# A change to a kernel

A Trainium2 kernel in Tile for eight cores. Each change is traced through the code before it is run; then its result is given, and at the end why.

## The inputs

From the reference program:

~~~python
D_MODEL = 1024
BATCH = 1
SEQ = 1024
DEPTH = 1
GRID_W = 64
HG_HEADS = 4
HG_DK = 128
HG_DV = 128
HG_W = HG_HEADS * HG_DK
HG_CHUNK = 64
AT_HEADS = 8
AT_KV_HEADS = 2
AT_GROUP = AT_HEADS // AT_KV_HEADS
AT_HD = 64
AT_W = AT_HEADS * AT_HD
AT_KV_W = AT_KV_HEADS * AT_HD
Q_BLOCK = 128
ROPE_THETA = 10000.0
ROPE_AXIS_DIM = AT_HD // 2
D_FF = 2816
CONV_W = 3
EPS = 1e-6
IN_SIZES = (HG_W, HG_W, HG_W, HG_W, HG_W,
            AT_W, AT_KV_W, AT_KV_W,
            D_MODEL, D_MODEL)
D_IN = int(sum(IN_SIZES))
IN_SPLITS = tuple(int(v) for v in np.cumsum(IN_SIZES)[:-1])
kernel_name = "hybrid_hgrn2_gqa2drope_convffn_encoder"
_first_inputs = setup_float32
_narrow_inputs = setup_float32
~~~

The reference program's inputs, by name, type and shape, before any split over the cores:

~~~text
x: bfloat16 [1, 1024, 1024]
norm1_g: bfloat16 [1, 1024]
w_in: bfloat16 [1, 1024, 5376]
hg_lb_fwd: bfloat16 [2, 512]
hg_lb_bwd: bfloat16 [2, 512]
hg_onorm_g: bfloat16 [1, 128]
q_norm_g: bfloat16 [1, 64]
k_norm_g: bfloat16 [1, 64]
w_branch_a: bfloat16 [1, 512, 1024]
w_branch_b: bfloat16 [1, 512, 1024]
w_out: bfloat16 [1, 1024, 1024]
norm2_g: bfloat16 [1, 1024]
w_up: bfloat16 [1, 1024, 5632]
conv_w: bfloat16 [1, 3, 5632]
conv_b: bfloat16 [1, 5632]
w_down: bfloat16 [1, 2816, 1024]
~~~

## The kernel

This version passes the check below.

~~~python
from contextlib import ExitStack
from itertools import cycle
import ml_dtypes
import numpy as np
import concourse.bass as bass
from concourse import mybir
from concourse.replica_groups import get_cc_xor_peer_info
BF = mybir.dt.bfloat16
FH = mybir.dt.float16
F32 = mybir.dt.float32
U8 = mybir.dt.uint8
AF = mybir.ActivationFunctionType
OP = mybir.AluOpType
AX = mybir.AxisListType
EPS = 1e-6
GROUPS = [list(range(8))]
def input_shard_spec():
    return {}
def _tables():
    bf = ml_dtypes.bfloat16
    eye = np.eye(128, dtype=np.float32)
    perm = np.stack([eye, eye[::-1]]).astype(bf)
    pos = np.arange(1024)
    inv = 10000.0 ** (-np.arange(0, 32, 2, dtype=np.float32) / 32.0)
    trig = []
    for d in range(2):
        t = pos if d == 0 else 1023 - pos
        cols = []
        for p in (t // 64, t % 64):
            ang = p.astype(np.float32)[:, None] * inv[None, :]
            cols.append((np.cos(ang), np.sin(ang)))
        cos, sin = (np.concatenate([cols[0][j], cols[1][j]], axis=1) for j in range(2))
        cs = np.stack([cos, sin], axis=1)
        trig.append(cs.reshape(8, 128, 64).transpose(1, 0, 2).reshape(128, 512))
    trig = np.stack(trig).astype(np.float16)
    hm = np.ones((8, 130), np.float32)
    hm[0, 0] = 0
    hm[7, 129] = 0
    core = np.concatenate([hm, (np.arange(8) % 2)[:, None].astype(np.float32)], axis=1).astype(bf)
    p = np.arange(128)
    amask = ((p[:, None] <= p[None, :]) & (p[:, None] // 64 == p[None, :] // 64)).astype(np.uint8)
    return perm, trig, core, amask
def kernel(tc, ins, outs):
    nc = tc.nc
    out = outs[0]
    pid = nc.partition_id()
    dirv = pid % 2
    head = pid // 2
    kvh = pid // 4
    perm_np, trig_np, core_np, amask_np = _tables()
    perm_d = nc.inline_tensor(perm_np, "c_perm")
    trig_d = nc.inline_tensor(trig_np, "c_trig")
    core_d = nc.inline_tensor(core_np, "c_core")
    amask_d = nc.inline_tensor(amask_np, "c_amask")
    x = ins["x"][0]
    w_in = ins["w_in"][0]
    w_up = ins["w_up"][0]
    w_down = ins["w_down"][0]
    V, S, G, T, Y = nc.vector, nc.scalar, nc.gpsimd, nc.tensor, nc.sync
    with ExitStack() as es:
        P = es.enter_context(tc.sbuf_pool(name="P", bufs=1))
        W = es.enter_context(tc.sbuf_pool(name="W", bufs=10))
        PS = es.enter_context(tc.psum_pool(name="PS", bufs=1))
        NB = {"s1": 2, "s2": 2, "pv": 1, "b1": 2, "gx": 1}
        def bank(shape, name="pb", tag="b1"):
            return PS.tile(shape, F32, name=name, tag=tag, bufs=NB[tag])
        esA = ExitStack()
        A = esA.enter_context(tc.sbuf_pool(name="A", bufs=1))
        esX = ExitStack()
        X = esX.enter_context(tc.sbuf_pool(name="X", bufs=1))
        perm = P.tile([128, 128], BF, name="perm")
        ident = P.tile([128, 128], BF, name="ident")
        G.dma_start(out=perm[:], in_=perm_d[bass.ds(dirv, 1), :, :].rearrange("a p f -> p (a f)"))
        nident = P.tile([128, 128], BF, name="nident")
        xall = X.tile([128, 8, 1024], BF, name="xall")
        xt = [xall[:, i, :] for i in range(8)]
        mypos = (dirv * (15 - 2 * pid) + pid) % 8
        win = X.tile([128, 8, 576], BF, name="win")
        def xload(i):
            Y.dma_start(out=xt[i][:], in_=x[bass.ds((dirv * (7 - 2 * i) + i) * 128, 128), :])
        def wcols(dst0, off, n):
            Y.dma_start(out=win[:, :, dst0:dst0 + n],
                        in_=w_in[:, bass.ds(off, n)].rearrange("(k p) c -> p k c", p=128))
        for i in range(4):
            xload(i)
        wcols(0, 1024 + dirv * 512 + head * 128, 128)
        wcols(256, 2560 + pid * 64, 64)
        wcols(320, 3072 + kvh * 64, 64)
        wcols(384, 512 + head * 128, 128)
        wcols(512, 3200 + kvh * 64, 64)
        xload(4)
        xload(5)
        xh = X.tile([2, 1024], BF, name="xh")
        Y.dma_start(out=xh[0:1, :], in_=x[bass.ds((pid * 128 + 1023) % 1024, 1), :])
        Y.dma_start(out=xh[1:2, :], in_=x[bass.ds((pid * 128 + 128) % 1024, 1), :])
        wcols(128, head * 128, 128)
        xload(6)
        xload(7)
        vrow = P.tile([128, 3, 128], BF, name="vrow")
        V.memset(vrow[0:32, 0, :], 0.0)
        epsc = P.tile([128, 1], F32, name="epsc")
        V.memset(epsc[:], EPS)
        S.preload_act_table_set("natural_log_exp_and_others")
        S.dma_start(out=vrow[0:8, 0, :], in_=ins["norm1_g"][0].rearrange("(r f) -> r f", f=128))
        S.dma_start(out=ident[:], in_=perm_d[0])
        G.dma_start(out=vrow[16:18, 0, :], in_=ins["hg_lb_fwd"][:, bass.ds(head * 128, 128)])
        G.dma_start(out=vrow[18:20, 0, :], in_=ins["hg_lb_bwd"][:, bass.ds(head * 128, 128)])
        G.dma_start(out=vrow[20:21, 0, :], in_=ins["hg_onorm_g"][:, :])
        G.dma_start(out=vrow[8:16, 0, :], in_=ins["norm2_g"][0].rearrange("(r f) -> r f", f=128))
        gqk = P.tile([128, 2, 64], BF, name="gqk")
        G.dma_start(out=gqk[:, 0, :], in_=ins["q_norm_g"][0:1, :].to_broadcast([128, 64]))
        G.dma_start(out=gqk[:, 1, :], in_=ins["k_norm_g"][0:1, :].to_broadcast([128, 64]))
        trig = A.tile([128, 8, 2, 32], FH, name="trig")
        G.dma_start(out=trig[:], in_=trig_d[bass.ds(dirv, 1), :, :].rearrange("a p (t c d) -> p (a t) c d", t=8, c=2))
        corec = P.tile([128, 131], BF, name="corec")
        G.dma_start(out=corec[:], in_=core_d[bass.ds(pid, 1), :].to_broadcast([128, 131]))
        amask = P.tile([128, 128], U8, name="amask")
        G.dma_start(out=amask[:], in_=amask_d[:, :])
        G.dma_start(out=vrow[0:44, 1, :], in_=ins["conv_w"][0, 0].rearrange("(r f) -> r f", f=128))
        G.dma_start(out=vrow[44:88, 1, :], in_=ins["conv_w"][0, 1].rearrange("(r f) -> r f", f=128))
        G.dma_start(out=vrow[0:44, 2, :], in_=ins["conv_w"][0, 2].rearrange("(r f) -> r f", f=128))
        G.dma_start(out=vrow[44:88, 2, :], in_=ins["conv_b"][0].rearrange("(r f) -> r f", f=128))
        def wtile():
            return W.tile([128, 4096], BF, name="wt", tag="wt")
        gp = []
        for i in range(5):
            t = wtile()
            tv = t[:].rearrange("p (k c) -> p k c", k=8)
            c0 = (2048, 4352, 4864, 3328, 3840)[i]
            Y.dma_start(out=tv, in_=w_in[:, c0:c0 + 512].rearrange("(k p) c -> p k c", p=128))
            gp.append(tv)
        wa = wtile()[:].rearrange("p (k c) -> p k c", k=4)
        Y.dma_start(out=wa, in_=ins["w_branch_a"][0].rearrange("(k p) c -> p k c", p=128))
        wb = wtile()[:].rearrange("p (k c) -> p k c", k=4)
        Y.dma_start(out=wb, in_=ins["w_branch_b"][0].rearrange("(k p) c -> p k c", p=128))
        wo = []
        for o in range(2):
            t = wtile()[:].rearrange("p (k c) -> p k c", k=4)
            Y.dma_start(out=t, in_=ins["w_out"][0][o * 512:(o + 1) * 512, :].rearrange("(k p) c -> p k c", p=128))
            wo.append(t)
        wu, wd = [None] * 11, [None] * 6
        def load_up(i, t, mid=None):
            t = t.rearrange("p (k g c) -> p k g c", k=8, g=2)
            for g in range(2):
                if g and mid:
                    mid()
                c0 = g * 2816 + i * 256
                Y.dma_start(out=t[:, :, g, :], in_=w_up[:, c0:c0 + 256].rearrange("(k p) c -> p k c", p=128))
            wu[i] = t
        def load_down(i, t):
            n = 4 if i < 5 else 2
            t = t.rearrange("p (k c) -> p k c", k=4)
            Y.dma_start(out=t[:, 0:n], in_=w_down[i * 512:i * 512 + n * 128, :].rearrange("(k p) c -> p k c", p=128))
            wd[i] = t
        ffn_order = []
        for i in range(6):
            ffn_order += [(load_up, 2 * i)] + ([(load_up, 2 * i + 1)] if i < 5 else []) + [(load_down, i)]
        onesm = P.tile([128, 128], BF, name="onesm")
        G.memset(onesm[:], 1.0 / 1024)
        onesh = P.tile([128, 128], BF, name="onesh")
        G.memset(onesh[:], 1.0 / 128)
        rmask = A.tile([128, 1024], BF, name="rmask")
        G.memset(rmask[:], 1.0)
        G.memset(rmask[:].rearrange("p (n c) -> p n c", c=64)[:, :, 0:1], 0.0)
        def rsqrt(dst, src, scale=1.0):
            S.activation(dst, src, AF.Ln, scale=scale, bias=epsc[:])
            S.activation(dst, dst, AF.Exp, scale=-0.5)
        uT = P.tile([128, 8, 1024], FH, name="uT", tag="uT")
        stat = A.tile([128, 16], F32, name="stat")
        permr = A.tile([128, 8, 128], FH, name="permr")
        vec = P.tile([128, 24], F32, name="vec")
        g1c, g2c, onc = vec[:, 0:8], vec[:, 8:16], vec[:, 20:21]
        corf = P.tile([128, 131], F32, name="corf")
        hmask, dflag = corf[:, 0:130], corf[:, 130:131]
        lbd = P.tile([128, 8], F32, name="lbd")
        lb, omlb, nomlb = lbd[:, 4:5], lbd[:, 5:6], lbd[:, 6:7]
        sg = A.tile([128, 1024], F32, name="sg", tag="sg")
        qh = A.tile([128, 1024], BF, name="qh")
        tok = A.tile([128, 8, 384], FH, name="tok")
        G.memset(tok[:, :, 320:384], 1.0)
        def sq_act(i):
            jk = A.tile([128, 1024], BF, name="jka", tag="ep")
            S.activation(jk[:], xt[i][:], AF.Square, scale=1.0 / 32, accum_out=stat[:, i:i + 1])
        def sq_dve(i):
            jk = A.tile([128, 1024], BF, name="jkv", tag="en")
            V.scalar_tensor_tensor(out=jk[:], in0=xt[i][:], scalar=1.0 / 1024, in1=xt[i][:],
                                   op0=OP.mult, op1=OP.mult, accum_out=stat[:, i:i + 1])
        def rs(p):
            i = p * 2
            rsqrt(stat[:, 8 + i:10 + i], stat[:, i:i + 2])
            for ii in (i, i + 1):
                V.tensor_scalar(out=permr[:, ii, :], in0=perm[:], scalar1=stat[:, 8 + ii:9 + ii], scalar2=None, op0=OP.mult)
        def tr(p, mid=None):
            for k2 in range(4):
                pt = bank([128, 2, 256], "tps", "s1" if k2 % 2 else "s2")
                for kk_ in range(2):
                    k = k2 * 2 + kk_
                    for q in range(2):
                        T.matmul(pt[:, kk_, q * 128:(q + 1) * 128], lhsT=xt[p * 2 + q][:, k * 128:(k + 1) * 128],
                                 rhs=permr[:, p * 2 + q, :], start=True, stop=True)
                for kk_ in range(2):
                    k = k2 * 2 + kk_
                    dst = uT[:, k, p * 256:(p + 1) * 256]
                    if k2 % 2 == 0:
                        S.activation(dst, pt[:, kk_, :], AF.Copy, scale=g1c[:, k:k + 1])
                    else:
                        V.tensor_scalar(out=dst, in0=pt[:, kk_, :], scalar1=g1c[:, k:k + 1], scalar2=None, op0=OP.mult)
                if k2 == 1 and mid:
                    mid()
        def tokproj(i):
            pp = bank([128, 320], "pp")
            for k in range(8):
                T.matmul(pp[:], lhsT=uT[:, k, i * 128:(i + 1) * 128], rhs=win[:, k, 256:576], start=(k == 0), stop=(k == 7))
            S.activation(tok[:, i, 0:320], pp[:], AF.Copy)
        def projp(pf, p, w0):
            for k in range(8):
                T.matmul(pf[:, (p % 2) * 256:(p % 2 + 1) * 256], lhsT=win[:, k, w0:w0 + 128], rhs=uT[:, k, p * 256:(p + 1) * 256],
                         start=(k == 0), stop=(k == 7))
        def sigmoid_exp(dst, src, tmp, scale=-1.0):
            S.activation(tmp, src, AF.Exp, scale=scale)
            S.activation(tmp, tmp, AF.Ln, bias=1.0)
            S.activation(dst, tmp, AF.Exp, scale=-1.0)
        gl = A.tile([128, 1024], F32, name="gl")
        xT = P.tile([128, 8, 130], BF, name="xT")
        uO = P.tile([128, 8, 130], FH, name="uO")
        ro = X.tile([128, 130], FH, name="ro")
        rsd = X.tile([128, 3], F32, name="rsd")
        rdiag = X.tile([128, 130], FH, name="rdiag")
        ones1 = X.tile([128, 128], FH, name="ones1")
        G.memset(ones1[:], 1.0)
        def own_rs():
            for j, pos in enumerate((mypos, (mypos + 7 + 2 * dirv) % 8, (mypos + 9 - 2 * dirv) % 8)):
                G.tensor_copy(out=rsd[:, j:j + 1], in_=stat[:, bass.ds(pos + 8, 1)])
            for j, c0, n, i0 in ((0, 1, 128, 0), (1, 0, 1, 127), (2, 129, 1, 0)):
                G.tensor_scalar(out=rdiag[:, c0:c0 + n], in0=ident[:, i0:i0 + n], scalar1=rsd[:, j:j + 1], scalar2=None, op0=OP.mult)
        cvec = P.tile([128, 176], F32, name="cvec")
        cwc = [cvec[:, 0:44], cvec[:, 44:88], cvec[:, 88:132]]
        cbc = cvec[:, 132:176]
        def own_tr(q):
            pt = bank([128, 4, 128], "xtp", "s2" if q else "s1")
            for j in range(4):
                k = q * 4 + j
                T.matmul(pt[:, j, :], lhsT=xall[:, bass.ds(mypos, 1), k * 128:(k + 1) * 128].rearrange("p a f -> p (a f)"), rhs=ident[:], start=True, stop=True)
            S.activation(xT[:, q * 4:q * 4 + 4, 1:129], pt[:], AF.Copy)
        def own_halo():
            pt = bank([128, 8, 2], "xhp", "b1")
            for k in range(8):
                T.matmul(pt[:, k, :], lhsT=xh[0:2, k * 128:(k + 1) * 128], rhs=ident[0:2, 0:2], start=True, stop=True)
            S.activation(xT[:, :, 0:130:129], pt[:], AF.Copy)
        cg = A.tile([128, 8, 2, 64], FH, name="cg")
        sgn = A.tile([128, 8, 2, 64], FH, name="sgn")
        ngqk = A.tile([128, 2, 64], BF, name="ngqk")
        G.tensor_scalar(out=ngqk[:], in0=gqk[:], scalar1=-1.0, scalar2=None, op0=OP.mult)
        for ax in range(2):
            for hh in range(2):
                d0 = ax * 32 + hh * 16
                s0 = ax * 32 + (1 - hh) * 16
                for dst, cs, g in ((cg, 0, gqk[:, :, d0:d0 + 16]), (sgn, 1, (gqk if hh else ngqk)[:, :, s0:s0 + 16])):
                    G.tensor_tensor(out=dst[:, :, :, d0:d0 + 16],
                                    in0=trig[:, :, cs:cs + 1, ax * 16:ax * 16 + 16].to_broadcast([128, 8, 2, 16]),
                                    in1=g.unsqueeze(1).to_broadcast([128, 8, 2, 16]), op=OP.mult)
        G.tensor_scalar(out=nident[:], in0=ident[:], scalar1=-1.0, scalar2=None, op0=OP.mult)
        qT = A.tile([128, 1024], FH, name="qT")
        kT = A.tile([128, 1024], FH, name="kT")
        G.memset(qT[64:128, :], 0.0)
        G.memset(kT[64:128, :], 0.0)
        G.memset(kT[64:65, :], 1.0)
        qk_t = {}
        def qk_sum(hf):
            qk = tok[:, hf * 4:hf * 4 + 4, 0:128]
            qsq = A.tile([128, 4, 128], BF, name="qsq", tag="qsq", bufs=1)
            V.tensor_tensor(out=qsq[:], in0=qk, in1=qk, op=OP.mult)
            qms = A.tile([128, 8], F32, name="qms", tag="qms", bufs=2)
            V.tensor_reduce(out=qms[:], in_=qsq[:].rearrange("p t (c d) -> p (t c) d", d=64), axis=AX.X, op=OP.add)
            qk_t[hf] = qms
        def qk_rms(hf):
            rsqrt(qk_t[hf][:], qk_t[hf][:], 1.0 / 64)
        def qk_rope(hf):
            ts = slice(hf * 4, hf * 4 + 4)
            qk = tok[:, ts, 0:128]
            qm2 = qk_t[hf][:].rearrange("p (t c) -> p t c", c=2)
            qn = A.tile([128, 4, 128], FH, name="qn", tag="qn", bufs=2)
            V.tensor_tensor(out=qn[:].rearrange("p t (c d) -> p t c d", d=64),
                            in0=qk.rearrange("p t (c d) -> p t c d", d=64),
                            in1=qm2.unsqueeze(3).to_broadcast([128, 4, 2, 64]), op=OP.mult)
            r1 = A.tile([128, 4, 128], FH, name="r1", tag="r1", bufs=1)
            V.tensor_tensor(out=r1[:], in0=qn[:], in1=cg[:, ts].rearrange("p t c d -> p t (c d)"), op=OP.mult)
            r2 = A.tile([128, 4, 128], FH, name="r2", tag="qsq", bufs=1)
            qn5 = qn[:].rearrange("p t (x h d) -> p (t x) h d", h=2, d=16)
            r25 = r2[:].rearrange("p t (x h d) -> p (t x) h d", h=2, d=16)
            sg5 = sgn[:, ts].rearrange("p t c (x h d) -> p (t c x) h d", h=2, d=16)
            for hh in range(2):
                V.tensor_tensor(out=r25[:, :, hh, :], in0=qn5[:, :, 1 - hh, :], in1=sg5[:, :, hh, :], op=OP.mult)
            qr = A.tile([128, 4, 128], FH, name="qr", tag="qn", bufs=2)
            V.tensor_tensor(out=qr[:], in0=r1[:], in1=r2[:], op=OP.add)
            qk_t[hf] = qr
        def qk_tr(hf):
            pt = bank([128, 512], "qkp", "s2")
            for j in range(4):
                T.matmul(pt[:, j * 128:(j + 1) * 128], lhsT=qk_t[hf][:, j, :], rhs=ident[:], start=True, stop=True)
            S.activation(kT[0:64, hf * 512:(hf + 1) * 512], pt[64:128, :], AF.Copy)
            S.activation(qT[0:64, hf * 512:(hf + 1) * 512], pt[0:64, :], AF.Copy, scale=0.125)
        kk = A.tile([128, 1024], BF, name="kk")
        bc = A.tile([128, 1024], F32, name="bc")
        b3 = bc[:].rearrange("p (n c) -> p n c", c=64)
        al = A.tile([128, 16], F32, name="al")
        kd = A.tile([128, 1024], BF, name="kd")
        qd = A.tile([128, 1024], BF, name="qd")
        graw = P.tile([128, 4, 130], BF, name="graw")
        gexg = P.tile([128, 8, 130], F32, name="gexg")
        gsig = P.tile([128, 20, 130], FH, name="gsig")
        og = P.tile([128, 4, 130], BF, name="og")
        nmx = A.tile([128, 2, 8], F32, name="nmx")
        kd2 = A.tile([128, 1024], BF, name="kd2")
        def smax(i, hf):
            ps = bank([128, 512], "smax", "s1")
            T.matmul(ps[:], lhsT=qT[:, i * 128:(i + 1) * 128],
                     rhs=kT[:, hf * 512:(hf + 1) * 512], start=True, stop=True)
            V.tensor_reduce(out=nmx[:, hf, i:i + 1], in_=ps[:], axis=AX.X, op=OP.max)
        def gate_units():
            n = 0
            for i in range(5):
                for c2 in range(2):
                    pg = bank([128, 2, 130], "pg", ("s2", "s2", "gx", "s1", "pv", "s1", "b1", "b1", "s2", "s2")[n])
                    for j in range(2):
                        c = c2 * 2 + j
                        for k in range(8):
                            T.matmul(pg[:, j, :], lhsT=gp[i][:, k, c * 128:(c + 1) * 128], rhs=uO[:, k, :],
                                     start=(k == 0), stop=(k == 7))
                        if j == 0:
                            yield
                    g0 = (0, 12, 16, 4, 8)[i] + c2 * 2
                    if g0 < 4:
                        S.activation(graw[:, g0:g0 + 2, :], pg[:], AF.Copy)
                    S.activation(gex(g0, g0 + 2), pg[:], AF.Exp, scale=-1.0)
                    n += 1
                    yield
        units = gate_units()
        gexp = []
        def gex(g0, g1):
            if 4 <= g0 < 12:
                return gexg[:, g0 - 4:g1 - 4, :]
            if g0 < 4:
                return gexg[:, g0:g1, :]
            return gexp[0][:, g0 - 12:g1 - 12, :]
        def gate_ln(g0, g1):
            S.activation(gex(g0, g1), gex(g0, g1), AF.Ln, bias=1.0)
        def gate_exp(g0, g1):
            S.activation(gsig[:, g0:g1, :], gex(g0, g1), AF.Exp, scale=-1.0)
        def fill(n=1):
            for _ in range(n):
                next(units, None)
        with tc.manual_schedule(engines={mybir.EngineType.Activation, mybir.EngineType.DVE, mybir.EngineType.PE}):
            vps = bank([128, 8], "vps", "gx")
            sq_act(0)
            V.scalar_tensor_tensor(out=qh[:, 0:512], in0=xt[1][:, 0:512], scalar=1.0 / 1024, in1=xt[1][:, 0:512],
                                   op0=OP.mult, op1=OP.mult, accum_out=stat[:, 1:2])
            sth = A.tile([128, 1], F32, name="sth")
            S.activation(qh[:, 512:1024], xt[1][:, 512:1024], AF.Square, scale=1.0 / 32, accum_out=sth[:])
            V.tensor_tensor(out=stat[:, 1:2], in0=stat[:, 1:2], in1=sth[:], op=OP.add)
            rs(0)
            sq_act(2)
            T.matmul(vps[:, 0:8], lhsT=vrow[0:8, 0, :], rhs=ident[0:8, 0:8], start=True, stop=True)
            V.tensor_copy(out=vec[:, 0:8], in_=vps[:])
            sq_dve(3)
            tr(0, lambda: rs(1))
            tr(1)
            f0 = bank([128, 512], "pf", "pv")
            projp(f0, 0, 0)
            projp(f0, 1, 0)
            def f_sig(hf):
                sl = slice(hf * 512, (hf + 1) * 512)
                S.activation(gl[:, sl], gl[:, sl], AF.Ln, bias=1.0)
                S.activation(sg[:, sl], gl[:, sl], AF.Exp, scale=-1.0)
                G.tensor_scalar(out=kk[:, sl], in0=sg[:, sl], scalar1=nomlb, scalar2=omlb, op0=OP.mult, op1=OP.add)
            def f_ln(hf):
                sl = slice(hf * 512, (hf + 1) * 512)
                S.activation(gl[:, sl], sg[:, sl], AF.Ln, scale=omlb, bias=lb)
            def f_scan(hf):
                sl = slice(hf * 512, (hf + 1) * 512)
                V.tensor_tensor_scan(out=bc[:, sl], data0=rmask[:, sl], data1=gl[:, sl], initial=0.0, op0=OP.mult, op1=OP.add)
                G.tensor_tensor(out=bm[:, hf * 8:hf * 8 + 8, :], in0=b3[:, hf * 8:hf * 8 + 8, :],
                                in1=b3[:, hf * 8:hf * 8 + 8, 31:32].to_broadcast([128, 8, 64]), op=OP.subtract)
            def f_exp(hf):
                sl = slice(hf * 512, (hf + 1) * 512)
                S.activation(en[:, sl], bmf[:, sl], AF.Exp, scale=-1.0)
                G.tensor_tensor(out=kd[:, sl], in0=kk[:, sl], in1=en[:, sl], op=OP.mult)
            def q_sig(hf, pq):
                sl = slice(hf * 512, (hf + 1) * 512)
                sq_ = A.tile([128, 512], F32, name="sq_", tag="sq_")
                sigmoid_exp(sq_[:], pq[:], sq_[:])
                if hf:
                    S.activation(qh[:, sl], pq[:], AF.Copy)
                    G.tensor_tensor(out=qh[:, sl], in0=qh[:, sl], in1=sq_[:], op=OP.mult)
                else:
                    V.tensor_tensor(out=qh[:, sl], in0=pq[:], in1=sq_[:], op=OP.mult)
            def q_exp(hf):
                sl = slice(hf * 512, (hf + 1) * 512)
                S.activation(ep[:, sl], bmf[:, sl], AF.Exp)
                G.tensor_tensor(out=qd[:, sl], in0=qh[:, sl], in1=ep[:, sl], op=OP.mult)
            bm = gl[:].rearrange("p (n c) -> p n c", c=64)
            bmf = gl[:]
            sq_act(4)
            tokproj(0)
            sq_dve(5)
            rs(2)
            tokproj(1)
            vps = bank([128, 32], "vpsb", "gx")
            T.matmul(vps[:, 0:32], lhsT=vrow[0:32, 0, :], rhs=ident[0:32, 0:32], start=True, stop=True)
            V.tensor_copy(out=vec[:, 8:24], in_=vps[:, 8:24])
            V.tensor_copy(out=corf[:], in_=corec[:])
            V.tensor_sub(out=lbd[:, 0:1], in0=vec[:, 16:17], in1=vec[:, 17:18])
            V.tensor_sub(out=lbd[:, 1:2], in0=vec[:, 18:19], in1=vec[:, 19:20])
            V.tensor_sub(out=lbd[:, 2:3], in0=lbd[:, 1:2], in1=lbd[:, 0:1])
            V.scalar_tensor_tensor(out=lbd[:, 4:5], in0=lbd[:, 2:3], scalar=dflag, in1=lbd[:, 0:1], op0=OP.mult, op1=OP.add)
            V.tensor_scalar(out=lbd[:, 5:6], in0=lbd[:, 4:5], scalar1=-1.0, scalar2=None, op0=OP.mult)
            tokproj(2)
            S.activation(gl[:, 0:512], f0[:], AF.Exp, scale=-1.0)
            sigmoid_exp(lbd[:, 4:6], lbd[:, 4:6], lbd[:, 0:2])
            def x67():
                sq_act(6)
                sq_dve(7)
                rs(3)
            tr(2, x67)
            tokproj(3)
            V.tensor_scalar(out=lbd[:, 6:7], in0=lbd[:, 5:6], scalar1=-1.0, scalar2=None, op0=OP.mult)
            ep = A.tile([128, 1024], BF, name="ep", tag="ep")
            en = A.tile([128, 1024], BF, name="en", tag="en")
            q0 = bank([128, 512], "pf", "gx")
            f1 = bank([128, 512], "pf", "pv")
            projp(q0, 0, 128)
            projp(q0, 1, 128)
            f_sig(0)
            tr(3)
            projp(f1, 2, 0)
            qk_sum(0)
            own_rs()
            own_tr(0)
            own_tr(1)
            own_halo()
            qk_rms(0)
            G.tensor_tensor(out=uO[:], in0=xT[:], in1=g1c.unsqueeze(2).to_broadcast([128, 8, 130]), op=OP.mult)
            tokproj(4)
            qk_rope(0)
            q_sig(0, q0)
            ps = bank([128, 130], "rpso", "s1")
            T.matmul(ps[:], lhsT=ones1[:], rhs=rdiag[:], start=True, stop=True)
            tokproj(5)
            S.activation(ro[:], ps[:], AF.Copy)
            tokproj(6)
            f_ln(0)
            tokproj(7)
            V.tensor_tensor(out=uO[:], in0=uO[:], in1=ro[:].unsqueeze(1).to_broadcast([128, 8, 130]), op=OP.mult)
            qk_tr(0)
            f_scan(0)
            projp(f1, 3, 0)
            qk_sum(1)
            qk_rms(1)
            f_exp(0)
            qk_rope(1)
            S.activation(gl[:, 512:1024], f1[:], AF.Exp, scale=-1.0)
            q1 = bank([128, 512], "pf", "gx")
            projp(q1, 2, 128)
            projp(q1, 3, 128)
            smax(0, 0)
            smax(1, 0)
            fill(1)
            qk_tr(1)
            f_sig(1)
            q_exp(0)
            f_ln(1)
            smax(2, 0)
            smax(3, 0)
            vps = bank([128, 176], "vps2", "b1")
            T.matmul(vps[:, 0:88], lhsT=vrow[0:88, 1, :], rhs=ident[0:88, 0:88], start=True, stop=True)
            T.matmul(vps[:, 88:176], lhsT=vrow[0:88, 2, :], rhs=ident[0:88, 0:88], start=True, stop=True)
            S.activation(cvec[:], vps[:], AF.Copy)
        esX.close()
        PT = esA.enter_context(tc.sbuf_pool(name="PT", bufs=1))
        gexp.append(PT.tile([128, 8, 130], F32, name="gexp"))
        nmb = PT.tile([128, 8], FH, name="nmb")
        aT = PT.tile([64, 1026], BF, name="aT")
        G.memset(aT[:, 0:1026:1025], 0.0)
        rden = PT.tile([64, 1024], F32, name="rden")
        def maxrow(hq):
            ts = slice(hq * 4, hq * 4 + 4)
            V.tensor_tensor(out=nmb[:, ts], in0=nmx[:, 0, ts], in1=nmx[:, 1, ts], op=OP.max)
        def putmax(hq):
            pm = bank([128, 512], "pm", "s2")
            for j in range(4):
                i = hq * 4 + j
                T.matmul(pm[64:65, j * 128:(j + 1) * 128], lhsT=nmb[:, i:i + 1], rhs=nident[:], start=True, stop=True)
            S.activation(qT[64:65, hq * 512:(hq + 1) * 512], pm[64:65, :], AF.Copy)
        last_exp = []
        def sexp(hq, kt):
            ps = bank([128, 512], "sexp", "s2")
            T.matmul(ps[:], lhsT=kT[:, kt * 128:(kt + 1) * 128], rhs=qT[:, hq * 512:(hq + 1) * 512], start=True, stop=True)
            pe = PT.tile([128, 512], FH, name="pe", tag="pe", bufs=6)
            last_exp[:] = [S.activation(pe[:], ps[:], AF.Exp)]
            return pe
        def pvmm(pv, kt, pe):
            T.matmul(pv[:], lhsT=tok[:, kt, 256:384], rhs=pe[:], start=(kt == 0), stop=(kt == 7))
        def attdiv(hq, pv):
            sl = slice(hq * 512, (hq + 1) * 512)
            S.activation(rden[:, sl], pv[64:128, :], AF.Ln)
            S.activation(rden[:, sl], rden[:, sl], AF.Exp, scale=-1.0)
            V.tensor_tensor(out=aT[:, 1 + hq * 512:1 + (hq + 1) * 512], in0=pv[0:64, :], in1=rden[:, sl], op=OP.mult)
        kdT = PT.tile([128, 8, 128], BF, name="kdT")
        asb = PT.tile([128, 8, 128], BF, name="asb")
        tn = PT.tile([128, 16, 128], BF, name="tn")
        oT = PT.tile([128, 1026], BF, name="oT")
        G.memset(asb[:], 0.0)
        G.memset(oT[:, 0:1026:1025], 0.0)
        def kdt(q):
            pt = bank([128, 4, 128], "kdp")
            n = 3 if q else 4
            for j in range(n):
                i = q * 4 + j
                T.matmul(pt[:, j, :], lhsT=kd2[:, i * 128:(i + 1) * 128], rhs=ident[:], start=True, stop=True)
            if q:
                T.matmul(pt[0:64, 3, :], lhsT=kd2[:, 896:960], rhs=ident[:], start=True, stop=True)
                S.activation(kdT[0:64, 7, :], pt[0:64, 3, :], AF.Copy)
            S.activation(kdT[:, q * 4:q * 4 + n, :], pt[:, 0:n, :], AF.Copy)
        def intra(q):
            pa = bank([128, 4, 128], "pa", "s1")
            pas.append(pa)
            for j in range(4):
                sl = slice((q * 4 + j) * 128, (q * 4 + j + 1) * 128)
                T.matmul(pa[:, j, :], lhsT=kd[:, sl], rhs=qd[:, sl], start=True, stop=True)
        def amsk(q):
            V.copy_predicated(out=asb[:, q * 4:q * 4 + 4, :], mask=amask[:].unsqueeze(1).to_broadcast([128, 4, 128]), data=pas[q][:])
        pu, pas = {}, []
        def umm(q):
            for o in range(2):
                pu[q, o] = bank([128, 4, 128], "pu%d" % o, "s1" if q else "b1")
            for j in range(8):
                n = q * 8 + j
                if n < 15:
                    hp = (n % 2) * 64
                    T.matmul(pu[q, n % 2][:, j // 2, :], lhsT=kdT[hp:hp + 64, n // 2, :], rhs=tok[hp:hp + 64, n // 2, 128:256],
                             start=True, stop=True)
        def state(n):
            src = pu[n // 8, n % 2][:, (n % 8) // 2, :]
            if n == 0:
                V.tensor_copy(out=tn[:, 1, :], in_=src)
            else:
                V.scalar_tensor_tensor(out=tn[:, n + 1, :], in0=tn[:, n, :], scalar=al[:, n:n + 1], in1=src,
                                       op0=OP.mult, op1=OP.add)
        def omm(hf):
            po = bank([128, 512], "po", "s1" if hf else "b1")
            for j in range(4):
                i = hf * 4 + j
                T.matmul(po[:, j * 128:(j + 1) * 128], lhsT=tok[:, i, 128:256], rhs=asb[:, i, :],
                         start=(j == 0), stop=False, skip_group_check=True)
            for j in range(8):
                n = hf * 8 + j
                if n:
                    T.matmul(po[:, j * 64:(j + 1) * 64], lhsT=tn[:, n, :], rhs=qd[:, n * 64:(n + 1) * 64],
                             start=False, stop=(j == 7), skip_group_check=True)
            if hf:
                V.tensor_copy(out=oT[:, 1 + hf * 512:1 + (hf + 1) * 512], in_=po[:])
            else:
                S.activation(oT[:, 1 + hf * 512:1 + (hf + 1) * 512], po[:], AF.Copy)
        snd = P.tile([128, 8, 130], BF, name="snd")
        recv = P.tile([128, 8, 130], BF, name="recv")
        sndb = P.tile([64, 8, 130], BF, name="sndb")
        recvb = P.tile([64, 8, 130], BF, name="recvb")
        def put(sn, src, i, eng):
            slot = dirv * (7 - 2 * i) + i
            eng.tensor_copy(out=sn[:, bass.ds(slot, 1), :], in_=src[:, i * 128:i * 128 + 130].unsqueeze(1))
        with tc.manual_schedule(engines={mybir.EngineType.PE, mybir.EngineType.DVE}):
            smax(0, 1)
            fill(1)
            smax(1, 1)
            fill(1)
            smax(2, 1)
            fill(1)
            smax(3, 1)
            maxrow(0)
            f_scan(1)
            q_sig(1, q1)
            smax(4, 0)
            fill(1)
            putmax(0)
            smax(4, 1)
            fill(1)
            pv = bank([128, 512], "pv0", "pv")
            pes = []
            for kt in range(8):
                pes.append(sexp(0, kt))
                if kt == 0:
                    G.tensor_tensor(out=al[:, 0:15].unsqueeze(2), in0=bm[:, 0:15, 63:64], in1=b3[:, 1:16, 31:32], op=OP.add)
                    with tc.issue_after(last_exp[0].ins):
                        S.activation(al[:, 0:15], al[:, 0:15], AF.Exp)
                        f_exp(1)
                    kd2v, kdv = (t[:, 0:960].rearrange("p (n c) -> p n c", c=64) for t in (kd2, kd))
                    for n0, n1 in ((0, 8), (8, 15)):
                        G.tensor_tensor(out=kd2v[:, n0:n1, :], in0=kdv[:, n0:n1, :],
                                        in1=al[:, n0:n1].unsqueeze(2).to_broadcast([128, n1 - n0, 64]), op=OP.mult)
                if kt < 6:
                    smax(5 + kt // 2, kt % 2)
                if kt == 2:
                    with tc.issue_after(last_exp[0].ins):
                        q_exp(1)
                if kt in (3, 5):
                    kdt(kt // 4)
                if kt:
                    pvmm(pv, kt - 1, pes[kt - 1])
                if kt == 6:
                    maxrow(1)
                    putmax(1)
                if kt == 6:
                    intra(0)
                    intra(1)
                    amsk(0)
                    amsk(1)
                if kt == 7:
                    umm(0)
                    for n in range(8):
                        state(n)
            pv0, pv = pv, bank([128, 512], "pv1", "gx")
            pes0, pes = pes, []
            for kt in range(8):
                pes.append(sexp(1, kt))
                if kt == 0:
                    pvmm(pv0, 7, pes0[7])
                    attdiv(0, pv0)
                if kt in (1, 2):
                    fill(1)
                if kt >= 2:
                    pvmm(pv, kt - 2, pes[kt - 2])
                if kt == 3:
                    umm(1)
                    for n in range(8, 15):
                        state(n)
                if kt == 5:
                    omm(0)
                    for i in range(3):
                        put(snd, oT, i, G)
                    for i in range(3):
                        put(sndb, aT, i, G)
                if kt in (5, 6):
                    fill(1)
                if kt in (3, 5):
                    with tc.issue_after(last_exp[0].ins):
                        (gate_ln if kt == 3 else gate_exp)(0, 4)
            V.scalar_tensor_tensor(out=og[:], in0=graw[:], scalar=onc, in1=gsig[:, 0:4, :], op0=OP.mult, op1=OP.mult)
            pvmm(pv, 6, pes[6])
            omm(1)
            pvmm(pv, 7, pes[7])
            for i in range(3, 8):
                put(snd, oT, i, V)
            with tc.issue_after(last_exp[0].ins), tc.manual_schedule(engines={mybir.EngineType.Activation}):
                attdiv(1, pv)
                fill(2)
                gate_ln(12, 20)
                fill(2)
                gate_exp(12, 20)
                fill(5)
            for i in range(3, 8):
                put(sndb, aT, i, V)
        with tc.collective(replica_groups=GROUPS, shared_outs=[recv[:], recvb[:]], sems=2) as cc:
            incs = [cc.remote_dma_broadcast_einops(rc[:], sn[:], remote_sem=sem, rearrange="R p S f -> S p R f")
                    for sn, rc, sem in ((snd, recv, cc.sems[0]), (sndb, recvb, cc.sems[1]))]
            for rc, sem, inc in zip((recv, recvb), cc.sems, incs):
                cc.wait_inc(sem, inc, acquire=[rc[:]])
        esA.close()
        ut2 = P.tile([128, 2, 4096], BF, name="ut2", tag="uT")
        W2 = es.enter_context(tc.sbuf_pool(name="W2", bufs=5))
        gate_dma = P.tile([64, 8], BF, name="gate_dma")
        with tc.manual_schedule(engines={mybir.EngineType.SP}):
            def gate_load():
                Y.dma_start(out=gate_dma[:], in_=sndb[:, :, 0])
            for i, (ld, a) in enumerate(ffn_order):
                if i == 5:
                    gate_load()
                if i < 2:
                    ld(a, ut2[:, i, :])
                elif 8 <= i < 13:
                    ld(a, W2.tile([128, 4096], BF, name="wt2", tag="wt2")[:])
                else:
                    ld(a, wtile()[:])
        B = es.enter_context(tc.sbuf_pool(name="B", bufs=1))
        with tc.manual_schedule(engines={mybir.EngineType.Activation, mybir.EngineType.DVE, mybir.EngineType.PE}):
            oh = B.tile([128, 4, 130], BF, name="oh")
            rv = recv[:].rearrange("p (h d) f -> p h d f", d=2)
            V.tensor_tensor(out=oh[:], in0=rv[:, :, 0, 0:130], in1=rv[:, :, 1, 129::-1], op=OP.add)
            osq = B.tile([128, 4, 130], BF, name="osq")
            V.tensor_tensor(out=osq[:], in0=oh[:], in1=oh[:], op=OP.mult)
            sga, sgb = gsig[:, 4:12, :], gsig[:, 12:20, :]
            ohg = B.tile([128, 4, 130], BF, name="ohg")
            rb = B.tile([128, 4, 130], BF, name="rb")
            rbv = recvb[:].rearrange("p (h d) f -> p h d f", d=2)
            V.tensor_copy(out=rb[0:64, :, :], in_=rbv[:, :, 0, :])
            V.tensor_copy(out=rb[64:128, :, :], in_=rbv[:, :, 1, 129::-1])
            G.tensor_tensor(out=ohg[:], in0=oh[:], in1=og[:], op=OP.mult)
            rot = cycle(("s1", "s1", "b1", "b1", "s2", "s2"))
            def rbank(shape, name):
                return bank(shape, name, next(rot))
            ors = B.tile([128, 4, 130], F32, name="ors")
            oa = B.tile([128, 4, 130], BF, name="oa")
            for q in range(2):
                ps = rbank([128, 2, 130], "ops")
                T.matmul(ps[:], lhsT=onesh[:], rhs=osq[:, q * 2:q * 2 + 2, :], start=True, stop=True)
                rsqrt(ors[:, q * 2:q * 2 + 2, :], ps[:])
            fill(1)
            for g0 in (4, 8):
                gate_ln(g0, g0 + 4)
                gate_exp(g0, g0 + 4)
            mT = B.tile([128, 8, 130], BF, name="mT")
            tbs = []
            for c2 in range(4):
                pb_ = rbank([128, 2, 130], "yb")
                for j in range(2):
                    c = c2 * 2 + j
                    for k in range(4):
                        T.matmul(pb_[:, j, :], lhsT=wb[:, k, c * 128:(c + 1) * 128], rhs=rb[:, k, :],
                                 start=(k == 0), stop=(k == 3))
                tb = B.tile([128, 2, 130], F32, name="tb", tag="tb", bufs=4)
                V.tensor_tensor(out=tb[:], in0=sgb[:, c2 * 2:c2 * 2 + 2, :], in1=pb_[:], op=OP.mult)
                if c2 < 2:
                    qs = slice(c2 * 2, c2 * 2 + 2)
                    V.tensor_tensor(out=oa[:, qs, :], in0=ohg[:, qs, :], in1=ors[:, qs, :], op=OP.mult)
                tbs.append(tb)
            for c2 in range(4):
                pa_ = rbank([128, 2, 130], "ya")
                for j in range(2):
                    c = c2 * 2 + j
                    for k in range(4):
                        T.matmul(pa_[:, j, :], lhsT=wa[:, k, c * 128:(c + 1) * 128], rhs=oa[:, k, :],
                                 start=(k == 0), stop=(k == 3))
                ta = B.tile([128, 2, 130], F32, name="ta", tag="ta", bufs=2)
                V.tensor_tensor(out=ta[:], in0=sga[:, c2 * 2:c2 * 2 + 2, :], in1=pa_[:], op=OP.mult)
                (G if c2 % 2 == 0 else V).tensor_tensor(out=mT[:, c2 * 2:c2 * 2 + 2, :], in0=ta[:], in1=tbs[c2][:], op=OP.add)
            hh_ = B.tile([128, 22, 128], BF, name="hh")
            pd = [bank([128, 512], "pd%d" % hf, ("gx", "pv")[hf]) for hf in range(2)]
            pd = {0: pd[0], 1: pd[0], 2: pd[1]}
            x2 = B.tile([128, 8, 130], F32, name="x2")
            x2b = B.tile([128, 8, 128], BF, name="x2b")
            hn = B.tile([128, 8, 130], FH, name="hn")
            hr = B.tile([128, 8, 130], FH, name="hr")
            sq2 = B.tile([128, 8, 130], BF, name="sq2")
            rp = rbank([128, 130], "rp")
            wps = [rbank([128, 2, 130], "wo") for _ in range(4)]
            def wo_mm(c2, ks):
                for j in range(2):
                    c = c2 * 2 + j
                    for k in ks:
                        T.matmul(wps[c2][:, j, :], lhsT=wo[k // 4][:, k % 4, c * 128:(c + 1) * 128], rhs=mT[:, k, :],
                                 start=(k == 0 and j == 0), stop=(k == 7 and j == 1), skip_group_check=True)
            wo_mm(0, range(4))
            wo_mm(1, range(4))
            for c2 in range(4):
                wo_mm(c2, range(4, 8) if c2 < 2 else range(8))
                cs = slice(c2 * 2, c2 * 2 + 2)
                V.tensor_tensor(out=x2[:, cs, :], in0=wps[c2][:], in1=xT[:, cs, :], op=OP.add)
                S.activation(sq2[:, cs, :], x2[:, cs, :], AF.Square)
                G.tensor_tensor(out=hr[:, cs, :], in0=x2[:, cs, :], in1=g2c[:, cs].unsqueeze(2).to_broadcast([128, 2, 130]), op=OP.mult)
                if c2:
                    S.activation(x2b[:, cs.start - 2:cs.start, :], x2[:, cs.start - 2:cs.start, 1:129], AF.Copy)
            G.tensor_copy(out=x2b[:, 6:8, :], in_=x2[:, 6:8, 1:129])
            RAW = 2
            ups = {j: rbank([128, 2, 130], "up") for j in range(RAW)}
            def up_mm(j, src, ks, skip=False):
                for g in (1, 0):
                    for k in ks:
                        T.matmul(ups[j][:, g, :], lhsT=wu[j // 2][:, k, g, (j % 2) * 128:(j % 2) * 128 + 128], rhs=src[:, k, :],
                                 start=(k == 0 and (g == 1 or not skip)), stop=(k == 7 and (g == 0 or not skip)), skip_group_check=skip)
            for k in range(6):
                T.matmul(rp[:], lhsT=onesm[:], rhs=sq2[:, k, :], start=(k == 0), stop=False)
            up_mm(0, hr, range(6), True)
            for k in range(6, 8):
                T.matmul(rp[:], lhsT=onesm[:], rhs=sq2[:, k, :], start=False, stop=(k == 7))
            up_mm(0, hr, range(6, 8), True)
            up_mm(1, hr, range(8))
            def resid(q):
                for c in range(2):
                    o = (q * 2 + c) % 4 if q < 3 else c
                    T.matmul(pd[q][:, o * 128:(o + 1) * 128], lhsT=x2b[:, q * 2 + c, :], rhs=ident[:],
                             start=(o == 0), stop=False, skip_group_check=True)
            for q in range(3):
                resid(q)
            rf = B.tile([128, 130], F32, name="rf")
            rsqrt(rf[:], rp[:])
            S.preload_act_table_set("silu_and_others")
            rh = B.tile([128, 130], FH, name="rh")
            V.tensor_tensor(out=rh[:], in0=rf[:], in1=hmask, op=OP.mult)
            for q in range(2):
                V.tensor_tensor(out=hn[:, q * 4:q * 4 + 4, :], in0=hr[:, q * 4:q * 4 + 4, :],
                                in1=rh[:].unsqueeze(1).to_broadcast([128, 4, 130]), op=OP.mult)
            for j in range(RAW):
                un = B.tile([128, 2, 130], F32, name="un%d" % j, tag="tb", bufs=4)
                V.tensor_tensor(out=un[:], in0=ups[j][:], in1=rh[:].unsqueeze(1).to_broadcast([128, 2, 130]), op=OP.mult)
                ups[j] = un
        COLS = ((0, 256), (256, 256), (512, 256), (768, 256))
        SENDS = ((0, 256, 0), (256, 256, 1), (512, 256, 2), (768, 128, 3), (896, 128, 3))
        def down(j, c0, n):
            o = c0 % 512 if c0 < 768 else 0
            T.matmul(pd[c0 // 256][:, o:o + n], lhsT=hh_[:, j, :], rhs=wd[j // 4][:, j % 4, c0:c0 + n],
                     start=False, stop=(j == 21), skip_group_check=True)
        cv = {}
        def up(j):
            if j < 19:
                ups[j] = rbank([128, 2, 130], "up")
                up_mm(j, hn, range(8))
                return
            ups[j] = {g: rbank([128, 130], "up") for g in (1, 0)}
            for g in (1, 0):
                for k in range(8):
                    T.matmul(ups[j][g][:], lhsT=wu[j // 2][:, k, g, (j % 2) * 128:(j % 2) * 128 + 128], rhs=hn[:, k, :],
                             start=(k == 0), stop=(k == 7))
        def conv(j):
            u = ups.pop(j)
            ps = u if j >= 19 else {g: u[:, g, :] for g in (1, 0)}
            a = {}
            for g in (1, 0):
                ct = g * 22 + j
                a[g] = B.tile([128, 128], F32, name="c0", tag="c0", bufs=4)
                S.activation(a[g][:], ps[g][:, 0:128], AF.Identity, scale=cwc[0][:, ct:ct + 1], bias=cbc[:, ct:ct + 1])
            for g, t in ((1, 1), (0, 1), (1, 2), (0, 2)):
                ct = g * 22 + j
                b = B.tile([128, 128], F32, name="c%d" % t, tag="c%d" % t, bufs=4)
                V.scalar_tensor_tensor(out=b[:], in0=ps[g][:, t:t + 128], scalar=cwc[t][:, ct:ct + 1], in1=a[g][:],
                                       op0=OP.mult, op1=OP.add)
                a[g] = b
            cv[j] = a
        def gate(j):
            c = cv.pop(j)
            sl_ = B.tile([128, 128], F32, name="sl_", tag="sl_", bufs=3)
            S.activation(sl_[:], c[1][:], AF.Silu)
            (G if j < 21 else V).tensor_tensor(out=hh_[:, j, :], in0=c[0][:], in1=sl_[:], op=OP.mult)
        osb = B.tile([128, 1024], BF, name="osb")
        everyt = P.tile([128, 8192], BF, name="every", tag="uT")
        outv = out[0].rearrange("(r p) f -> p r f", p=128)
        with tc.manual_schedule(engines={mybir.EngineType.PE, mybir.EngineType.DVE, mybir.EngineType.Activation}):
            done = 0
            for j in range(22):
                if j >= RAW:
                    up(j)
                conv(j)
                if j >= 1:
                    gate(j - 1)
                while done < (j - 3 if j < 10 else j - 2):
                    down(done, 0, 512)
                    done += 1
            gate(21)
            down(19, 0, 512)
            for j in range(8):
                down(j, 512, 256)
            down(20, 0, 512)
            down(8, 512, 256)
            down(21, 0, 512)
            S.activation(osb[:, 0:256], pd[0][:, 0:256], AF.Copy)
            V.tensor_copy(out=osb[:, 256:512], in_=pd[0][:, 256:512])
            for j in range(9, 22):
                down(j, 512, 256)
            V.tensor_copy(out=osb[:, 512:768], in_=pd[2][:, 0:256])
            S.dma_start(out=outv[:, 0, 0:512], in_=osb[:, 0:512])
            S.dma_start(out=outv[:, 0, 512:768], in_=osb[:, 512:768])
            for c in (6, 7):
                pl = rbank([128, 128], "pd3")
                T.matmul(pl[:], lhsT=x2b[:, c, :], rhs=ident[:], start=True, stop=False)
                for j in range(22):
                    T.matmul(pl[:], lhsT=hh_[:, j, :], rhs=wd[j // 4][:, j % 4, c * 128:c * 128 + 128], start=False, stop=(j == 21))
                if c == 6:
                    V.tensor_copy(out=osb[:, 768:896], in_=pl[:])
                else:
                    S.activation(osb[:, 896:1024], pl[:], AF.Copy)
            S.dma_start(out=outv[:, 0, 768:1024], in_=osb[:, 768:1024])
        ehs = [everyt[:, c0 * 8:(c0 + n) * 8].rearrange("p (r f) -> p r f", r=8) for c0, n in COLS]
        with tc.collective(replica_groups=GROUPS, shared_outs=ehs, sems=4) as cc:
            for arm in tc.SwitchCoreId([mybir.EngineType.Pool, mybir.EngineType.SP], n=128):
                rank = arm.logical % 8
                for c0, n, i in SENDS:
                    if rank:
                        eh, sem = ehs[i], cc.sems[i]
                        peer = get_cc_xor_peer_info(arm.logical, rank)
                        cc.remote_dma(eh[:, rank, c0 % 256:c0 % 256 + n], osb[:, c0:c0 + n], remote_sem=sem, pid=peer.peer_pid,
                                      routing_id=peer.peer_routing_id, dma_engine_mask=peer.peer_dma_mask)
                if rank == 0:
                    cc.wait_entry_barrier(synchronizes=[gate_dma[:]])
                    inc = sum(bin(get_cc_xor_peer_info(arm.logical + r, r).peer_dma_mask).count("1") for r in range(1, 8))
                    for (c0, n), eh, sem in zip(COLS, ehs, cc.sems):
                        cc.wait_inc(sem, inc * (1 + (c0 == 768)), acquire=[eh])
                    with tc.manual_schedule(engines={mybir.EngineType.SP}):
                        for (c0, n), eh in zip(COLS, ehs):
                            Y.dma_start(out=outv[:, 1:8, c0:c0 + n], in_=eh[:, 1:8, :])
~~~

## The check

Each version is built for the chip and then run in the instruction-level simulator with its race detector on. The run must end, and the outputs must be finite and agree with the reference within bounds. A version can fail by a data race, a semaphore race, a deadlock, NaN or inf, wrong values, a read of memory that it has not written, or a refusal by the build. The simulator fills memory that was never written with NaN and refuses most reads of bytes that still belong to an earlier tile. Tile gives a tile its slot at its first write; tiles of one tag take their slots in the order in which the code first writes them, while other ready work may be reordered; a deadlock over slots is found when the kernel is built. The race detector takes semaphore waits and drains, with what follows from them, as order. Queue order serves between TensorE's matmuls and transposes, except in the row-tile case below; on another engine it does not order a compute instruction's write after an earlier compute instruction's read, whatever the distance. It also counts as data races, when nothing orders them, two engines on one PSUM bank and 32-partition quadrant, reads included; two matmuls from different row tiles of one tiling mode into one bank and quadrant; and two Pool instructions in which different Q7 cores both read or both write the same 16 partitions, the cores being counted from each operand's start partition. A wait on an engine's compute instruction covers its earlier compute instructions. Most reads of SBUF or PSUM bytes last written under another tensor's name are refused, padding included.

## Change 1, to the kernel above

~~~diff
--- before.py
+++ after.py
@@ -592,11 +592,13 @@
                     G.tensor_tensor(out=al[:, 0:15].unsqueeze(2), in0=bm[:, 0:15, 63:64], in1=b3[:, 1:16, 31:32], op=OP.add)
                     with tc.issue_after(last_exp[0].ins):
                         S.activation(al[:, 0:15], al[:, 0:15], AF.Exp)
-                        f_exp(1)
                     kd2v, kdv = (t[:, 0:960].rearrange("p (n c) -> p n c", c=64) for t in (kd2, kd))
                     for n0, n1 in ((0, 8), (8, 15)):
                         G.tensor_tensor(out=kd2v[:, n0:n1, :], in0=kdv[:, n0:n1, :],
                                         in1=al[:, n0:n1].unsqueeze(2).to_broadcast([128, n1 - n0, 64]), op=OP.mult)
+                if kt == 1:
+                    with tc.issue_after(last_exp[0].ins):
+                        f_exp(1)
                 if kt < 6:
                     smax(5 + kt // 2, kt % 2)
                 if kt == 2:
~~~

### Trace

1. The diff has two hunks in the first `for kt in range(8)` loop. Hunk one deletes `f_exp(1)` from the `issue_after` block at `kt == 0`, where it stood before the two `kd2` multiplies. Hunk two adds `f_exp(1)` under `issue_after(last_exp[0].ins)` at `kt == 1`, before the `smax` of that trip. The buffers touched are `gl` (as `bmf`), `en`, `kk` and `kd`, and through `kd` also `kd2`. No tag, bank, shape or semaphore is named anew.

2. What the moved call does with `hf = 1`: `sl = slice(512, 1024)`. ScalarE writes `en[:, 512:1024]` from `bmf[:, 512:1024]` with scale -1, then Pool writes `kd[:, 512:1024]` through `G.tensor_tensor(out=kd[:, sl], in0=kk[:, sl], in1=en[:, sl], op=OP.mult)`.

3. Inputs at the new place. `bmf[:, 512:1024]` is written by the subtract in `f_scan(1)`, traced before the loop. `kk[:, 512:1024]` is written in `f_sig(1)`. Both come earlier under their own names, so the moved call itself reads written bytes.

4. Is `en[:, 512:1024]` disturbed? The tile `en` takes tag `en` after the `jkv` tiles of `sq_dve`, and `f_exp(0)` wrote its first half already. The only writer of the upper half is `f_exp(1)`, whose product is its only reader.

5. Who reads `kd`? Three places: `kd2` at `kt == 0`, and `intra(0)` and `intra(1)` at `kt == 6`. For `intra`, `sl` spans 0 to 512 and 512 to 1024. Both `f_exp` calls are traced before `kt == 6`, so those matmuls get written data.

6. The `kd2` reads by hand. `kdv` is `kd[:, 0:960]` viewed as 15 chunks of 64. The first trip, `(0, 8)`, reads columns 0 to 511, written by `f_exp(0)` in the earlier block. The second trip, `(8, 15)`, reads columns 8*64 = 512 to 15*64 - 1 = 959. Before the change those columns came from `f_exp(1)`, a few lines above.

7. Does any other line write `kd[:, 512:960]` first? `kd = A.tile([128, 1024], BF, name="kd")` has its own name and tag with one buffer. There is no memset of it: the `G.memset` calls cover `onesm`, `onesh`, `rmask`, `tok`, `ones1`, `qT`, `kT`, `aT`, `asb` and `oT`. Its writers are only `f_exp(0)` and `f_exp(1)`. Hence at `kt == 0` columns 512 to 959 have no writer.

8. Could reordering rescue it, since Pool is not in the manual schedule's engine set? Tile derives dependencies from the order in which accesses are traced. The `(8, 15)` multiply is traced as a read of `kd[:, 512:960]` at `kt == 0`, and the write at `kt == 1` is therefore a write after that read. The scheduler keeps the read first; no permitted order puts the write ahead of it.

9. Might the values go unused? `kdt(1)` at `kt == 5` transposes `kd2[:, 512:896]` and `kd2[:, 896:960]` into `kdT`. `umm(1)` multiplies these, `state(8)` to `state(14)` fold them into `tn[:, 9]` to `tn[:, 15]`, and `omm(1)` places them in `oT`. The content is live.

10. Remaining places. The `al` exponent stays at `kt == 0`, before the multiplies that read it. At `kt == 1`, `last_exp` names the second score exponent, on the same engine as the moved activation, an edge to an earlier instruction, so no cycle arises. `q_exp(1)` at `kt == 2` writes `ep` and `qd`, neither touched. The `pe` ring of six is written in unchanged order.

11. Weighing: the one fault is the Pool read of `kd[:, 512:960]` before anything has written it. It holds on every schedule, and the ordering is respected, so it is not a race. Wrong values in `kd2` and `tn` would only follow from it. The forecast is a read of never-written memory.

Verdict before the run: it reads memory that it has not written, or goes out of bounds (chance of passing: 2 in 100).

### Result

The version read memory that it had not written, or went out of bounds.

~~~text
concourse.bass_interp.WorkerFailure: Worker process crashed during simulation: 1 (exit code 1), 2 (exit code 1), 3 (exit code 1), 4 (exit code 1), 5 (exit code 1), 6 (exit code 1), 7 (exit code 1), 8 (exit code 1)
Worker 1 raised RuntimeError: Attempt to read data for sbuf tensor kd_228 (id: 55) accessed memory that's uninitialized
(The other workers' errors are in this exception's `raised`, and on stderr.)
~~~

## Trying a fix

Steps 6 and 7 found this fault: the message's kd_228 is the tile `kd`, whose columns 512 to 959 the `(8, 15)` multiply reads at `kt == 0`. The message names no columns. The repair must place that multiply after the moved `f_exp(1)`, yet before `kdt(1)`.

~~~diff
--- before.py
+++ after.py
@@ -593,11 +593,11 @@
                     with tc.issue_after(last_exp[0].ins):
                         S.activation(al[:, 0:15], al[:, 0:15], AF.Exp)
+                if kt == 1:
+                    with tc.issue_after(last_exp[0].ins):
+                        f_exp(1)
                     kd2v, kdv = (t[:, 0:960].rearrange("p (n c) -> p n c", c=64) for t in (kd2, kd))
                     for n0, n1 in ((0, 8), (8, 15)):
                         G.tensor_tensor(out=kd2v[:, n0:n1, :], in0=kdv[:, n0:n1, :],
                                         in1=al[:, n0:n1].unsqueeze(2).to_broadcast([128, n1 - n0, 64]), op=OP.mult)
-                if kt == 1:
-                    with tc.issue_after(last_exp[0].ins):
-                        f_exp(1)
                 if kt < 6:
                     smax(5 + kt // 2, kt % 2)
~~~

Both `kd2` multiplies now follow `f_exp(1)` at `kt == 1`, so all 960 columns of `kd` are written before they are read. `kdt(0)` at `kt == 3` and `kdt(1)` at `kt == 5` still come later, and `al` is ready since `kt == 0`. No tile, bank or ring is added. The remaining risk is a wait that closes a cycle, and none is visible: everything points to earlier instructions. Chance of passing: 94 in 100.

The patched version passed the check.

The pass confirms that writing `kd` before both multiplies removes the refusal and that the new trip brings no other failure in the check; the patched version was not run on a chip. The patch cures the fault. It gives up the early place of the `(0, 8)` multiply, which reads only the half that `f_exp(0)` wrote: it could have stayed at `kt == 0`, with only the `(8, 15)` multiply moved.

## Why change 1 failed

Tile takes dependencies from the order in which accesses are traced, so a write traced after a read is held behind it and cannot supply its data. The rule on unwritten memory comes from the check. Before the change, `f_exp(1)` stood directly above the multiplies and each had its writer.

A chip would be harmed (not run): the refusal is the simulator's, and the read stays ahead of the write, so `kd2[:, 512:960]` would be built from bytes that `f_exp(1)` has not yet written and flow through `kdT`, `tn` and `oT` to the output.

The trace in hindsight. Steps 6 and 7 decided it, on the column ranges and on the list of writers, and step 8 rightly closed the doubt about reordering. The patched version fits all three: with the write traced first, the read was accepted.

Step 1 miscounts: the printed diff has one hunk that holds both edits, not two hunks, which changes nothing in the argument. Step 9's path to the output was not reached in the failing run.

To carry over. When a helper call is moved later in the traced order, as to a later loop trip, list the column ranges it writes and check that each reader now traced ahead of it still has a writer traced before that reader for those columns. Tile keeps the traced order of a read and a later write, so it will not repair the move.
